# A change to a kernel

A Trainium2 kernel in raw Bass for eight cores. Each change is traced through the code before it is run; then its result is given, and at the end why.

## The inputs

From the reference program:

~~~python
D_MODEL = 1024
BATCH = 16
SEQ = 256
DEPTH = 1
DEC_BATCH = 2
DEC_SEQ = 1024
PAST_LEN = 512
GRID_W = 64
ML_HEADS = 4
ML_HEAD_DIM = D_MODEL // ML_HEADS
ML_WIDTH = ML_HEADS * ML_HEAD_DIM
DA_HEADS = 8
DA_HEAD_DIM = D_MODEL // (2 * DA_HEADS)
DA_V_DIM = 2 * DA_HEAD_DIM
DA_QK_WIDTH = 2 * DA_HEADS * DA_HEAD_DIM
DA_WIDTH = DA_HEADS * DA_V_DIM
D_FF = 2816
N_MOD = 9
N_GATE_COLS = 4 * ML_HEADS
CHUNK = 128
Q_BLOCK = 128
ROPE_BASE = 10000.0
EPS = 1e-6
IN_SIZES = (ML_WIDTH, ML_WIDTH, ML_WIDTH, ML_WIDTH, N_GATE_COLS,
            DA_QK_WIDTH, DA_QK_WIDTH, DA_WIDTH, D_MODEL, D_MODEL)
D_IN = 4 * ML_WIDTH + N_GATE_COLS + 2 * DA_QK_WIDTH + DA_WIDTH + 2 * D_MODEL
def setup_inputs(seed: int = 0) -> dict:
    key = jax.random.key(seed)
    ks = iter(jax.random.split(key, 48))
    nrm = lambda shape, s: jax.random.normal(next(ks), shape, jnp.float32) * s
    D, F = D_MODEL, D_FF
    i_b = nrm((DEPTH, 2, 1, ML_HEADS), 0.1)
    f_b = jnp.linspace(3.0, 6.0, ML_HEADS) + nrm((DEPTH, 2, 1, ML_HEADS), 0.1)
    return {
        'x_prompt': nrm((BATCH, SEQ, D), 1.0),
        'x_sample': nrm((DEC_BATCH, DEC_SEQ, D), 1.0),
        'c': nrm((DEC_BATCH, D), 1.0),
        'cache_k': nrm((DEC_BATCH, DEPTH, PAST_LEN, DA_HEADS, 2, DA_HEAD_DIM), 1.0),
        'cache_v': nrm((DEC_BATCH, DEPTH, PAST_LEN, DA_HEADS, DA_V_DIM), 1.0),
        'state_C': nrm((DEC_BATCH, DEPTH, 2, ML_HEADS, ML_HEAD_DIM, ML_HEAD_DIM), 0.05),
        'state_n': nrm((DEC_BATCH, DEPTH, 2, ML_HEADS, ML_HEAD_DIM), 0.1),
        'state_m': nrm((DEC_BATCH, DEPTH, 2, ML_HEADS), 1.0),
        'c_ctx': nrm((D,), 1.0),
        'w_ada': nrm((DEPTH, D, N_MOD * D), 0.5 * D ** -0.5),
        'b_ada': nrm((DEPTH, N_MOD * D), 0.02),
        'g_norm': 1.0 + nrm((DEPTH, 3, D), 0.05),
        'ffn1_w1': nrm((DEPTH, D, F), D ** -0.5),
        'ffn1_w3': nrm((DEPTH, D, F), D ** -0.5),
        'ffn1_w2': nrm((DEPTH, F, D), F ** -0.5),
        'ffn2_w1': nrm((DEPTH, D, F), D ** -0.5),
        'ffn2_w3': nrm((DEPTH, D, F), D ** -0.5),
        'ffn2_w2': nrm((DEPTH, F, D), F ** -0.5),
        'w_in': nrm((DEPTH, D, D_IN), D ** -0.5),
        'b_gate': jnp.concatenate([i_b, f_b], axis=2).reshape(DEPTH, N_GATE_COLS),
        'g_qn': 1.0 + nrm((DEPTH, DA_HEAD_DIM), 0.05),
        'g_kn': 1.0 + nrm((DEPTH, DA_HEAD_DIM), 0.05),
        'lam_q1': nrm((DEPTH, DA_HEAD_DIM), 0.1),
        'lam_k1': nrm((DEPTH, DA_HEAD_DIM), 0.1),
        'lam_q2': nrm((DEPTH, DA_HEAD_DIM), 0.1),
        'lam_k2': nrm((DEPTH, DA_HEAD_DIM), 0.1),
        'g_sub': 1.0 + nrm((DEPTH, DA_V_DIM), 0.05),
        'g_mh': 1.0 + nrm((DEPTH, ML_HEADS, ML_HEAD_DIM), 0.05),
        'w_br_m': nrm((DEPTH, ML_WIDTH, D), ML_WIDTH ** -0.5),
        'w_br_d': nrm((DEPTH, DA_WIDTH, D), DA_WIDTH ** -0.5),
        'w_out': nrm((DEPTH, D, D), D ** -0.5),
    }
~~~

## The kernel

This version passes the check below. Parts that the changes do not touch are left out, as marked.

~~~python
import math
from contextlib import ExitStack
import numpy as np
import concourse.bass as bass
import concourse.mybir as mybir
from concourse.bass_utils import run_bass_kernel_spmd
F32 = mybir.dt.float32
BF16 = mybir.dt.bfloat16
AF = mybir.ActivationFunctionType
ALU = mybir.AluOpType
AX = mybir.AxisListType
D = 1024
KC = 8
# ... lines 14 to 39 left out
def declare(nc):
    I, O = {}, {}
# ... lines 42 to 52 left out
    ):
        I[name] = nc.dram_tensor(name, list(shape), F32, kind="ExternalInput").ap()
# ... lines 55 to 57 left out
    ):
        O[name] = nc.dram_tensor(name, list(shape), F32, kind="ExternalOutput").ap()
    return I, O
def allocate(nc, st):
    T = NS()
    def sb(name, shape, dt=F32, stack=st):
        return stack.enter_context(nc.sbuf_tensor(name, list(shape), dt))
    T.ps = [st.enter_context(nc.psum_tensor("ps%d" % i, [128, 512], F32)) for i in range(6)]
    T.pst = [st.enter_context(nc.psum_tensor("pst%d" % i, [128, 1024], BF16)) for i in range(2)]
    for nm in ("idf", "onesf"):
        T.__setattr__(nm, sb(nm, [128, 128]))
    T.idb = sb("idb", [128, 128], BF16)
    T.onesb = sb("onesb", [128, 128], BF16)
    T.mneg = [sb("mneg%d" % d, [128, 128], BF16) for d in range(2)]
    T.eps = sb("epst", [128, 1])
    T.ring = [sb("wring%d" % i, [128, 4096], BF16) for i in range(4)]
    T.stage = [sb("stage%d" % i, [128, D]) for i in range(2)]
    T.sqb = [sb("nm_sqb%d" % i, [128, 1024], BF16) for i in range(4)]
    T.rstd = [sb("nm_rstd%d" % i, [128, 512]) for i in range(2)]
    T.hh = sb("hh", [128, 3, KC, 512], BF16)
    T.x0 = sb("x0", [128, KC, 512])
    T.x1 = sb("x1", [128, KC, 256])
    T.silu_c = sb("silu_c", [128, 16], BF16)
    T.craw = sb("craw", [128, 16])
    T.bada = sb("bada", [128, 72])
    T.gnorm = sb("gnorm", [128, 24])
    T.mods = sb("mods", [128, 72, 2])
    T.modA = sb("modA", [128, 3, KC, 2])
    T.modB = sb("modB", [128, 3, KC, 2])
    T.modG = sb("modG", [128, 3, KC, 2])
    T.perm = sb("a_perm", [128, 128], BF16)
    T.blk = sb("a_blk", [128, 128], BF16)
    T.arena = sb("arena", [128, 106176 // 4])
    def at(off, shape, dt=F32, parts=128):
        n = math.prod(shape)
        w = n if dt == F32 else n // 2
        v = T.arena[0:parts, off // 4:off // 4 + w]
        if dt != F32:
            v = v.bitcast(dt)
        if len(shape) == 1:
            return v
        names = " ".join("abc"[:len(shape)])
        return v.rearrange("p (%s) -> p %s" % (names, names), **dict(zip("abc", shape)))
# ... lines 101 to 109 stand in the diff
    T.mh = [NS(), NS()]
    for B, qk, tk in zip(T.mh, (24576, 43008), (30720, 64000)):
# ... lines 112 to 116 left out
    T.nu = [at(49152 + 512 * i, [256], BF16, 64) for i in range(3)]
    T.colo = at(50688, [7, 64])
    T.colx = at(52480, [7, 64])
    T.Cb = [at(54272 + 1032 * d, [2, 258], BF16) for d in range(2)]
    T.ibc = [at(56336 + 512 * d, [256], BF16) for d in range(2)]
    T.qi = [at(57360 + 1024 * d, [2, 256], BF16) for d in range(2)]
    T.C0 = [at(59408 + 2048 * d, [2, 256]) for d in range(2)]
    T.gmh = at(63504, [8])
    T.n0 = at(63536, [16])
    T.gb = at(63600, [2], F32, 64)
    T.m0s = at(63608, [1], F32, 64)
    T.g1 = at(63616, [12], F32, 64)
    T.nn = at(63664, [32])
    T.r4 = at(63792, [3, 8])
    T.ss = at(63888, [2, 8])
    T.wg = at(64000, [6, KC, 64], BF16)
    T.gmu = at(70144, [1 + 2 * 768], F32, 64)
    T.FX = [at(76296 + 5120 * i, [512 + 768], F32, 64) for i in range(3)]
    T.FO = [at(91656 + 1536 * i, [128 + 256], F32, 64) for i in range(3)]
    T.CO = [at(96264 + 2048 * i, [128 + 256 + 128], F32, 64) for i in range(3)]
    T.WX, T.WO = T.FX[1], T.FX[2]
    T.Dm = [at(76288 + 4608 * i, [6, 384], BF16) for i in range(2)]
    T.kw = [at(85504 + 2048 * u, [2, 2, 256], BF16) for u in range(2)]
    T.sT = [at(89600 + 1536 * u, [2, 384], BF16) for u in range(3)]
    T.h = at(94208, [3, 512])
    T.hn = at(100352, [3, 512], BF16)
    T.junk = at(103424, [256], BF16)
    T.tf = T.rstd
    T.Co = [T.stage[i // 2][:, (i % 2) * 512:(i % 2 + 1) * 512] for i in range(4)]
    T.kcol = [at(104416 + 64 * i, [16]) for i in range(2)]
    T.lamt = at(104544, [4, 64])
    T.lsc = at(105568, [4])
    T.gat = at(105584, [3])
    T.lnq = at(105596, [1])
    T.ra = at(105600, [3, 8])
    T.ss2 = at(105696, [2, 8])
    T.sq = {"q0": T.sqb[0][:, 0:512], "k0": T.sqb[0][:, 512:1024], "k1": T.sqb[1][:, 0:512], "k2": T.sqb[1][:, 512:1024],
            "q1": T.sqb[2][:, 0:256]}
    T.xg = {"q1": T.sqb[2][:, 256:512], "k1": T.sqb[3][:, 0:512], "k2": T.sqb[3][:, 512:1024]}
    T.vst = [at(30816 + 2048 * i, [2, 256]) for i in range(2)]
    T.xraw = [at(34912 + 2048 * i, [512]) for i in range(2)]
    T.v2 = [at(off, [12, 2, 130], BF16) for off in (24576, 43008)]
    T.qT = [at(off, [NOWN], BF16) for off in (39008, 40544)]
    T.kT = [at(off, [1536], BF16) for off in (94688, 82144)]
    T.attT = at(12288, [KC, NOWN], BF16)
    T.Es = at(49248, [2, 12, 256], BF16)
    T.Ep = [at(61536 + 2048 * u, [2, 2, 256], BF16) for u in range(2)]
    T.ckT = at(65632, [8, 512], BF16)
    T.cv = at(73824, [4, 8, 130], BF16)
    T.kn = [at(85216 + 2048 * i, [512]) for i in range(2)]
    T.o = at(89312, [3, 256])
    T.t = [at(92384 + 1024 * i, [256]) for i in range(2)]
    T.ob = at(97760, [3, 256], BF16)
    T.rs = {"q0": at(99296, [512]), "k0": at(101344, [512]), "q1": at(103392, [256])}
    T.cos, T.sin = T.stage
    T.ta, T.tb = T.rstd
    T.mgw = [at(off, [4096], BF16) for off in (24576, 32768, 61440, 69632)]
    T.wow = [at(off, [4096], BF16) for off in (77824, 86016)]
    T.t2 = at(40960, [512])
    T.yT = at(43008, [KC, NOWN], BF16)
    T.sg = [at(55296 + 2048 * i, [512]) for i in range(2)]
    T.t1 = at(59392, [512])
    T.w2f = at(61120, [4 * NFF * 256], BF16)
    return T
def semaphores(nc, st):
    S = NS()
    for nm in (
        "pconst", "vconst",
        "ad_in", "ad_si", "ada", "mod", "ad_mm", "ad_ev", "ad_tr", "ad_md",
        "nsq", "nss", "nrt", "nrx", "hh",
        "h1", "h3", "sil", "mul", "o", "res",
# ... lines 188 to 194 stand in the diff
        "g4", "sgm", "y", "wo", "x2",
        "yst",
# ... lines 197 to 200 left out
    S.xld = many("xld", 3)
    S.aw = many("awl", 2)
    S.wr = many("wr", 4)
    S.w2 = many("w2d", 4)
    S.mgw = many("mgw", 4)
    S.wow = many("wow", 2)
    S.nvs = many("nvs", 2)
    S.nks = many("nks", 2)
    S.cl = many("cl", 2)
    S.aw0 = many("aw0", 4)
    S.cst = many("cst", 4)
# ... lines 212 to 267 left out
def core_tokens(h):
    D = lambda u: [("D", u, h, 0), ("D", u, h, 1)]
    ST = lambda u: [("ST", u, h, 0), ("ST", u, h, 1)]
    return ([("PF", h, 0)] + D(0) + [("S", 0, h), ("KT", 0, h), ("PF", h, 1)] + D(1) + [("S", 1, h), ("AV", 0, h), ("KT", 1, h)]
            + ST(0) + [("SQ", 0, h)] + D(2) + [("IB", h, 0), ("IB", h, 1), ("S", 2, h), ("AV", 1, h)] + ST(1)
            + [("SQ", 1, h), ("AV", 2, h)])
def weave(core, fills):
# ... lines 275 to 278 left out
            k += 1
        out.append(t)
# ... lines 281 to 287 stand in the diff
    out = [q[0], kk[0], q[1], ("MS", h, "q0"), kk[1], ("MS", h, "k0"), kk[2], ("MS", h, "q1"), ("KC", h), v[0], ("PM", h, "q1"), v[1],
           ("PM", h, "k1"), v[2], ("PM", h, "k2")]
    return [t for t in out if t]
# ... lines 291 to 298 left out
def mixer_order():
    F = lambda us: [("F",) + u for u in us]
    o = [("F", "o", c, g) for c in range(8) for g in range(2)]
    out = o[:8] + [("GPX",), ("GPO",)] + o[8:] + F(of_head(0, "qkv")) + F(of_head(1, "qk")) + [("GTX",), ("GTO",)] + F(of_head(0, "x"))
    q0, k0, _ = attn_fills(0)
    first = [("F", "av", 0, i) for i in range(6)] + q0 + k0
    rest = [F(of_head(1, "vx")), F(of_head(2, "qkvx")), F(of_head(3, "qkvx")), first]
    for h in range(4):
        core = core_tokens(h)
        if h:
# ... lines 309 to 318 stand in the diff
DTOK = [t for t in ORDER if t[0] in ("PF", "ST", "AV")]
# ... lines 320 to 325 stand in the diff
SQTOK = [[t for t in FILLS if t[0] in ("aq", "ak") and (t[2] == 0) == p] for p in (False, True)]
QKTOK = [t for t in ORDER if t[0] == "PM" or t[0] == "MS" and t[2] != "q1"]
PVTOK = [t for t in FILLS if t[0] == "av" and t[2] < 2]
# ... lines 329 to 332 left out
def qk_count(h, kind):
    return QKTOK.index(("PM" if kind in ("q1", "k1", "k2") else "MS", h, kind)) + 1
def fill_engine(u):
    if u[0] == "av":
# ... lines 337 to 343 left out
    if u[0] == "v":
        return "A"
# ... lines 346 to 358 stand in the diff
    if u[0] == "ak":
        return 512 * u[2], 512
# ... lines 361 to 380 left out
        self.I, self.O = declare(nc)
        self.T = allocate(nc, st)
        self.S = semaphores(nc, st)
# ... lines 384 to 386 left out
def sp_program(k):
    nc, T, S, I, O = k.nc, k.T, k.S, k.I, k.O
    Y = nc.sync
    Y.dma_start(out=T.craw[:], in_=I["cv"]).then_inc(S.ad_in, 16)
    Y.dma_start(out=T.bada[:], in_=I["b_ada"]).then_inc(S.ad_in, 16)
    Y.dma_start(out=T.gnorm[:], in_=I["g_norm"]).then_inc(S.ad_in, 16)
    c0 = 0
    for g in range(3):
# ... lines 395 to 413 stand in the diff
            Y.dma_start(out=O["nm"][:, d, :], in_=T.g1[32 * d:32 * d + 8, 5:6]).then_inc(S.g_st, 16)
    for t in ORDER:
        if t[0] == "PF" and t[1] < 3:
            h, d = t[1], t[2]
            Y.wait_ge(S.xv, X_AT[t][1])
            Y.dma_start(out=T.C0[d][:], in_=I["sC"][d, h + 1].rearrange("(dc p) v -> p dc v", p=128)).then_inc(S.cl[d], 16)
        elif t[0] == "ST":
            u, h, d = t[1:]
            i = STTOK.index(t)
            e, n = X_AT[t]
# ... lines 424 to 430 stand in the diff
                Y.dma_start(out=T.cos[:], in_=I["rope"][0]).then_inc(S.a_rp, 16)
                Y.dma_start(out=T.sin[:], in_=I["rope"][1]).then_inc(S.a_rp, 16)
        elif t[0] == "F" and t[1] == "av" and t[3] < 2:
            p, u = t[2], t[3]
            Y.wait_ge(S.pv, FILL_AT[t[1:]][1])
            Y.dma_start(out=O["nv"][u * 256:(u + 1) * 256, p * 256:(p + 1) * 256].rearrange("(t p) c -> p t c", p=128),
                        in_=T.vst[u]).then_inc(S.nvs[u], 16)
        elif t[0] == "MS" and t[2] == "k0":
            h = t[1]
            Y.wait_ge(S.qk, qk_count(h, "k0"))
            Y.dma_start(out=O["nkT"][h], in_=T.kn[h % 2]).then_inc(S.nks[h % 2], 16)
    for oc in range(KC):
        Y.wait_ge(S.res, 48 + 2 * oc + 2)
        Y.dma_start(out=O["yT"][oc, :, 0:512], in_=T.x0[:, oc, :]).then_inc(S.yst, 16)
        Y.dma_start(out=O["yT"][oc, :, 512:768], in_=T.x1[:, oc, :]).then_inc(S.yst, 16)
    Y.wait_ge(S.yst, 16 * 16)
    for i in range(4):
        Y.wait_ge(S.cst[i], 64)
    Y.wait_ge(S.g_st, 48)
    for i in range(2):
        Y.wait_ge(S.nvs[i], 64)
        Y.wait_ge(S.nks[i], 64)
def pool_ffn_gate_load(k, run, w1, w3, cg):
    G, T, S = k.nc.gpsimd, k.T, k.S
# ... lines 455 to 458 left out
        G.dma_start(out=T.ring[slot][:, 0:KC * nc], in_=src[:, c0:c0 + KC * nc]).then_inc(S.wr[slot], 16)
def pool_ada_load(k, b):
    G, T, S = k.nc.gpsimd, k.T, k.S
    if b >= 6:
        G.wait_ge(S.ad_mm, b - 5)
    G.dma_start(out=T.aw[b % 2][:].rearrange("p k n -> p (k n)"), in_=k.I["w_ada"][b]).then_inc(S.aw[b % 2], 16)
def pool_ffn1_loads(k):
    G, T, S, I = k.nc.gpsimd, k.T, k.S, k.I
    ada = 4
    for cg in range(6):
# ... lines 469 to 474 left out
        if cg == 1 or cg == 4:
            for q in range(4):
                if cg == 4:
                    G.wait_ge(S.o, 6 * (q + 1))
                G.dma_start(out=T.w2[:, q * 2816:(q + 1) * 2816], in_=I["f1w2"][cg // 4, q]).then_inc(S.w2[q], 16)
# ... lines 480 to 482 left out
def pool_ffn2_loads(k):
    G, T, S, I = k.nc.gpsimd, k.T, k.S, k.I
    for cg in range(6):
# ... lines 486 to 490 left out
        if cg == 1:
            G.wait_ge(S.x2, 16)
            for q in range(4):
                G.dma_start(out=T.w2f[:, q * 5632:(q + 1) * 5632], in_=I["f2w2"][q]).then_inc(S.w2[q], 16)
def pool_ml_load(k, b):
    G, T, S = k.nc.gpsimd, k.T, k.S
# ... lines 497 to 501 left out
    G.dma_start(out=T.ring[slot][:], in_=k.I["w_ml"][b]).then_inc(S.wr[slot], 16)
def last_fill(b):
    return max(i for i, u in enumerate(FILLS) if block_of(u) == b)
def pool_mixer(k):
    nc, T, S, I = k.nc, k.T, k.S, k.I
    G = nc.gpsimd
    loads = {FILLS[last_fill(b - 4)]: b for b in range(4, 14)}
    for t in ORDER:
        kind = t[0]
        if kind == "F" and t[1:] == ("av", 0, 0):
            G.wait_ge(S.av, ATOK.index(("AV", 2, 2)) + 1)
            G.memset(T.v2[0][:, :, :, 128:130], 1.0).then_inc(S.a_one, 1)
        if kind == "TR" and t[1:] == (3, 1):
            G.wait_ge(S.xv, X_AT[t][1])
            G.wait_ge(S.av, 12)
# ... lines 517 to 519 left out
            G.dma_start(out=T.ckT.rearrange("p a b -> p (a b)"), in_=I["ckT"]).then_inc(S.a_ck, 16)
            G.dma_start(out=T.cv[:, :, :, 0:128].rearrange("p a b c -> p (a b) c"), in_=I["cvv"].rearrange("p (a c) -> p a c", c=128)).then_inc(S.a_ck, 16)
# ... lines 522 to 527 left out
        if kind == "F" and t[1] in ("aq", "ak") and t[3] == 0:
            part, h = t[1][1] + "0", t[2]
            G.wait_ge(S.pv, FILL_AT[t[1:]][1])
            if h:
                G.wait_ge(S.x, XTOK.index(("MS", h - 1, part)) + 1)
            x = T.xraw[part == "k0"]
            G.tensor_tensor(T.sq[part], x, x, ALU.mult).then_inc(S.sqp, 1)
        if kind == "MS" and t[2] == "k0":
            h = t[1]
            G.wait_ge(S.qk, qk_count(h, "k0"))
# ... lines 538 to 542 left out
def pool_program(k):
    nc, T, S, I = k.nc, k.T, k.S, k.I
    G, ch = nc.gpsimd, k.vp
# ... lines 546 to 551 left out
    G.affine_select(T.mneg[0][:], T.mneg[0][:], [[1, 128]], ALU.is_ge, NEG, base=0, channel_multiplier=-1).then_inc(S.pconst, 1)
    G.affine_select(T.mneg[1][:], T.mneg[1][:], [[-1, 128]], ALU.is_ge, NEG, base=0, channel_multiplier=1).then_inc(S.pconst, 1)
    for b in range(4):
# ... lines 555 to 566 stand in the diff
        G.memset(t[:, 0:128], 0.0)
    for t in T.CO:
        G.memset(t[:, 0:128], -3.0e38)
        inst = G.memset(t[:, 384:512], -3.0e38)
    inst.then_inc(S.g_pad, 1)
    pool_mixer(k)
    for j in range(4):
        slot, _ = RING[("mg", j)]
        G.wait_ge(S.pj, 1 + last_fill(10 + j))
        G.dma_start(out=T.ring[slot][:], in_=I["w_mg"][j]).then_inc(S.wr[slot], 16)
# ... lines 577 to 579 left out
    for j in range(4):
# ... lines 581 to 583 left out
        G.dma_start(out=T.mgw[j], in_=I["w_mg"][4 + j]).then_inc(S.mgw[j], 16)
    G.wait_ge(S.ob, 8)
    for og in range(2):
        G.dma_start(out=T.wow[og], in_=I["w_mg"][8 + og]).then_inc(S.wow[og], 16)
    pool_ffn2_loads(k)
def pe_norm(k, j, n):
    nc, T, S = k.nc, k.T, k.S
    E = nc.tensor
    ps = T.pst[j % 2][:].bitcast(F32)
    if j >= 2:
        E.wait_ge(S.nrt, j - 1)
    if j == 3:
        E.wait_ge(S.ad_md, 14)
# ... lines 597 to 602 left out
    T, S, E = k.T, k.S, k.nc.tensor
# ... lines 604 to 628 left out
    T, S, E = k.T, k.S, k.nc.tensor
    scv = T.silu_c[:].rearrange("p (w kc) -> p kc w", w=2)
    ps = T.pst[0][:].bitcast(F32)
# ... lines 632 to 638 left out
    T, S, E = k.T, k.S, k.nc.tensor
    ps = T.pst[1][:].bitcast(F32)
# ... lines 641 to 647 left out
    T, S, E = k.T, k.S, k.nc.tensor
# ... lines 649 to 694 left out
def pe_ffn2(k):
    T, S, E = k.T, k.S, k.nc.tensor
    g3 = T.gT.rearrange("p (f n) -> p f n", f=NFF)
    for i, (fc, g) in enumerate(F2SEQ):
# ... lines 699 to 702 left out
        if i in (0, 3):
            E.wait_ge(S.hh, 7 + i // 3)
        if i < 3:
            E.wait_ge(S.x2, 12 + 2 * i)
# ... lines 707 to 719 left out
    for n in range(16):
# ... lines 721 to 730 left out
        for fc in range(NFF):
            if n < 2 and fc == NFF - 1:
                E.wait_ge(S.mul, 66 + 42 + g + 1)
# ... lines 734 to 739 stand in the diff
    if i >= 2:
        e, n = X_AT[XTOK[i - 2]]
        E.wait_ge(S.xa if e == "A" else S.xv, n)
# ... lines 743 to 746 left out
def pe_fill(k, u):
# ... lines 748 to 753 left out
    else:
        E.wait_ge(S.res, 48)
        E.wait_ge(S.hh, 4 + n)
# ... lines 757 to 779 left out
def pe_gates_others(k):
    T, S, E = k.T, k.S, k.nc.tensor
    E.wait_ge(S.hh, 6)
    E.wait_ge(S.g_wg, 16)
# ... lines 784 to 802 left out
def pe_rows_out(k, out, r, t0, n, stop):
    T, E = k.T, k.nc.tensor
    for i in range(3):
        inst = E.matmul(out, T.idb[0:64, r:r + 1].to_broadcast([64, 128]), T.nu[i][:, t0:t0 + n], start=(i == 0), stop=stop and i == 2)
# ... lines 807 to 813 stand in the diff
        if kind == "F":
            pe_fill(k, t[1:])
# ... lines 816 to 837 left out
        elif kind == "S":
# ... lines 839 to 843 left out
            if i >= 1:
                E.wait_ge(S.sd, i)
# ... lines 846 to 863 left out
            inst.then_inc(S.x, 1)
        elif kind == "ST":
# ... lines 866 to 872 stand in the diff
                for st in range(2):
                    w = T.kw[u][:, d, st, dc * 128:(dc + 1) * 128]
                    E.matmul(ps[:, dc * 256:(dc + 1) * 256], w, B.vo[:, 2 * u + st, :], start=(st == 0), stop=(st == 1))
                    inst = E.matmul(den[:, dc:dc + 1], w, one, start=(st == 0), stop=(st == 1))
            inst.then_inc(S.x, 1)
        elif kind == "PF":
# ... lines 879 to 885 stand in the diff
            for dc in range(2):
                for f in range(6):
                    w = B.kx[:, d, f, dc * 128:(dc + 1) * 128]
                    E.matmul(ps[:, dc * 256:(dc + 1) * 256], w, B.vx[:, f, :], start=(f == 0), stop=(f == 5))
                    inst = E.matmul(den[:, dc:dc + 1], w, one, start=(f == 0), stop=(f == 5))
            inst.then_inc(S.x, 1)
        elif kind == "AV":
# ... lines 893 to 899 stand in the diff
                E.wait_ge(S.tf, i)
                E.wait_ge(S.nb, i)
            if u == 2:
                E.wait_ge(S.xv, X_AT[("PF", h, 1)][1])
                E.wait_ge(S.qi, 2 * h + 2)
            for d in range(2):
                for tt in (d, 1 - d):
# ... lines 907 to 909 left out
                    if u == 2:
                        parts += [(T.qi[d][:, dc, tt * 128:(tt + 1) * 128], T.Cb[d][:, dc, 0:256], T.Cb[d][:, dc, 256:257]) for dc in range(2)]
# ... lines 912 to 914 left out
            inst.then_inc(S.av, 1)
# ... lines 916 to 924 left out
        elif kind == "MS":
# ... lines 926 to 928 left out
            E.wait_ge(S.a_ck, 32)
            E.wait_ge(S.sqa if part == "q1" else S.sqp, sq_count(h, part))
            E.matmul(ps[:, 0:n], T.blk[:], T.sq[part], start=True, stop=True).then_inc(S.x, 1)
        elif kind == "PM":
# ... lines 933 to 935 left out
            E.wait_ge(S.a_ck, 32)
            E.wait_ge(S.pa, xg_count(h, part))
            E.matmul(ps[:, 0:n], T.perm[:], T.xg[part], start=True, stop=True).then_inc(S.x, 1)
        elif kind == "KC":
            h = t[1]
            ps = x_bank(k, t).bitcast(F32)
            E.wait_ge(S.sqa, sq_count(h, "k2"))
            for kt in range(8):
                inst = E.matmul(ps[:, 2 * kt:2 * kt + 2], T.sq["k1" if kt < 4 else "k2"][:, (kt % 4) * 128:(kt % 4 + 1) * 128],
                                T.blk[:, 0:128:64], start=True, stop=True)
            inst.then_inc(S.x, 1)
        elif kind == "SC":
            h, i = t[1:]
# ... lines 949 to 955 stand in the diff
            elif i == 2 or i == 4:
                E.wait_ge(S.qk, qk_count(h, "k1" if i == 2 else "k2"))
            if n == 6:
                E.wait_ge(S.a_ck, 64)
# ... lines 960 to 974 left out
        elif kind == "AO":
# ... lines 976 to 981 left out
            else:
                E.wait_ge(S.tf, len(ATOK))
                E.wait_ge(S.nb, len(ATOK))
                E.wait_ge(S.a_one, 3)
            E.wait_ge(S.pv, max(FILL_AT[f][1] for f in FILLS if f[0] == "av" and f[1] == p))
            if u < 2:
                E.wait_ge(S.vb, PVTOK.index(("av", p, u)) + 1)
# ... lines 989 to 1008 left out
def pe_merge_bank(k, p):
# ... lines 1010 to 1018 left out
    elif last[0] == "w":
        E.wait_ge(S.x2, 8 * last[1] + last[2] + 1)
# ... lines 1021 to 1153 left out
def act_attn_unit(k, u, ps):
# ... lines 1155 to 1157 left out
    A.wait_ge(S.a_in, 32)
    if h:
        A.wait_ge(S.qk, qk_count(h - 1, part))
        A.wait_ge(S.x, XTOK.index(("MS", h - 1, "q1") if part == "q1" else ("KC", h - 1)) + 1)
    A.activation(out=T.sq[part], in_=ps[:, 0:n], func=AF.Square).then_inc(S.sqa, 1)
    A.activation(out=T.xg[part], in_=ps[:, 0:n], func=AF.Copy, scale=T.gat[:, 0:1] if part == "q1" else T.gat[:, 1:2]).then_inc(S.pa, 1)
# ... lines 1164 to 1168 left out
def act_mixer(k):
    T, S, A = k.T, k.S, k.nc.scalar
    for t in ORDER:
# ... lines 1172 to 1175 left out
        elif kind == "GPX":
            A.wait_ge(S.nrx, 6)
            A.wait_ge(S.g_pad, 1)
# ... lines 1179 to 1187 left out
        elif kind == "GTX":
# ... lines 1189 to 1192 left out
            A.copy(T.colx[:].rearrange("p i r -> p (i r)"), T.pst[1][:].bitcast(F32)[:, 0:448]).then_inc(S.g_cx, 1)
        elif kind == "GTO":
            A.wait_ge(S.g_ao, 1)
            A.copy(T.WO[:, 0:256], T.CO[0][:, 128:384]).then_inc(S.g_wo, 1)
# ... lines 1197 to 1199 left out
            A.copy(T.WO[:, 768:896], T.g1[:, 3:4].to_broadcast([64, 128])).then_inc(S.g_wo, 1)
            A.wait_ge(S.g_to, 1)
            A.copy(T.colo[:].rearrange("p i r -> p (i r)"), T.pst[0][:].bitcast(F32)[:, 0:448]).then_inc(S.g_co, 1)
            A.wait_ge(S.g_co, 1)
            A.wait_ge(S.g_cx, 1)
        elif kind == "D":
# ... lines 1206 to 1208 left out
            A.wait_ge(S.x, XTOK.index(t) + 1)
            if h >= 2:
                A.wait_ge(S.sd, STOK.index(("S", u, h - 2)) + 1)
            A.activation(out=T.Dm[h % 2][:, 2 * u + d, 0:256], in_=ps[:, 0:256], func=AF.Exp, bias=T.colo[:, d, r:r + 1])
            A.activation(out=T.Dm[h % 2][:, 2 * u + d, 256:384], in_=ps[:, 256:384], func=AF.Exp, bias=T.colo[:, 1 - d, r:r + 1]).then_inc(S.xa, 1)
        elif kind == "IB":
            h, d = t[1:]
            ps = T.pst[XTOK.index(t) % 2][:].bitcast(F32)
            r = row(2, h, d)
            A.wait_ge(S.x, XTOK.index(t) + 1)
            if h:
                A.wait_ge(S.qi, 2 * (h - 1) + d + 1)
# ... lines 1221 to 1227 stand in the diff
        elif kind == "AV":
            u, h = t[1:]
            i = ATOK.index(t)
# ... lines 1231 to 1235 left out
        elif kind == "SQ":
            u, h = t[1:]
            A.wait_ge(S.nb, ATOK.index(("AV", u, h)) + 1)
# ... lines 1239 to 1249 left out
        elif kind == "MS":
            h, part = t[1:]
            n = T.sq[part].shape[-1]
            A.wait_ge(S.x, XTOK.index(t) + 1)
            if h:
                A.wait_ge(S.qk, qk_count(h - 1, part))
            A.activation(out=T.rs[part], in_=T.pst[XTOK.index(t) % 2][:].bitcast(F32)[:, 0:n], func=AF.Ln, scale=1.0 / 64.0,
                         bias=T.eps[:, 0:1]).then_inc(S.xa, 1)
            A.wait_ge(S.xa, X_AT[t][1])
# ... lines 1259 to 1262 left out
        elif kind == "KC":
            h = t[1]
            A.wait_ge(S.x, XTOK.index(t) + 1)
            A.activation(out=T.kcol[h % 2], in_=T.pst[XTOK.index(t) % 2][:].bitcast(F32)[:, 0:16], func=AF.Ln, scale=1.0 / 64.0,
                         bias=T.eps[:, 0:1]).then_inc(S.xa, 1)
            A.wait_ge(S.xa, X_AT[t][1])
            k.va.inc(A.activation(out=T.kcol[h % 2], in_=T.kcol[h % 2], func=AF.Exp, scale=-0.5))
            k.va.wait()
        elif kind == "SC":
# ... lines 1272 to 1275 left out
            if SCTOK.index(t) == 0:
                A.wait_ge(S.xv, X_AT[("TR", 3, 1)][1])
# ... lines 1278 to 1495 left out
def dve_fill(k, u):
# ... lines 1497 to 1500 left out
    if u[0] == "av":
# ... lines 1502 to 1505 left out
        if i < 2:
            if p:
                V.wait_ge(S.nvs[i], 16 * p)
                V.wait_ge(S.vb, PVTOK.index(("av", p - 1, i)) + 1)
# ... lines 1510 to 1514 left out
    if u[0] in ("aq", "ak"):
# ... lines 1516 to 1519 left out
        V.tensor_copy(T.xraw[part == "k0"], ps[:]).then_inc(S.pv, 1)
        return
    if u[1] >= 2:
        V.wait_ge(S.av, ATOK.index(("AV", 2, u[1] - 2)) + 1)
# ... lines 1524 to 1531 left out
            V.tensor_scalar(B.kx[:, d, f, :], ps[:, 0:256], T.colx[:, f, row(2, h, d):row(2, h, d) + 1], None, ALU.mult)
        inst = V.tensor_copy(B.vx[:, f, :], ps[:, 256:512])
    inst.then_inc(S.pv, 1)
def dve_mixer(k):
    T, S, V, ch = k.T, k.S, k.nc.vector, k.vv
    den = T.ps[5]
    V.wait_ge(S.g_in, 80)
    V.wait_ge(S.g_pad, 1)
    V.tensor_scalar(T.g1[:, 0:1], T.gb[:, 1:2], -1.0, None, ALU.mult).then_inc(S.g_nb, 1)
    V.wait_ge(S.a_in, 32)
    ch.inc(V.memset(T.lnq, math.log(0.125)))
    for i in range(2):
        ch.inc(V.tensor_tensor(T.lamt[:, 2 * i], T.lamt[:, 2 * i], T.lamt[:, 2 * i + 1], ALU.mult))
    ch.inc(V.tensor_scalar(T.gat[:, 2:3], T.gat[:, 2:3], 1.0 - LAM_INIT, None, ALU.mult))
    ch.wait()
    V.tensor_reduce(T.lsc[:, 0:2], T.lamt[:, 0:4:2, :], AX.X, ALU.add).then_inc(S.a_lam, 1)
    for t in ORDER:
        kind = t[0]
        if kind == "F":
# ... lines 1551 to 1564 left out
        elif kind == "S":
# ... lines 1566 to 1568 left out
            V.wait_ge(S.xa, X_AT[("D", u, h, 1)][1])
            if h:
                V.wait_ge(S.av, ATOK.index(("AV", u, h - 1)) + 1)
# ... lines 1572 to 1576 left out
            inst.then_inc(S.sd, 1)
        elif kind == "KT":
            u, h = t[1:]
            ps = T.pst[XTOK.index(t) % 2][:]
            V.wait_ge(S.x, XTOK.index(t) + 1)
            if h:
                V.wait_ge(S.x, XTOK.index(("ST", u, h - 1, 1)) + 1)
            for d in range(2):
                r = row(u, h, d)
# ... lines 1586 to 1596 stand in the diff
            V.wait_ge(S.cl[d], 16 * (h + 1))
            if h:
                V.wait_ge(S.av, ATOK.index(("AV", 2, h - 1)) + 1)
            r = row(2, h, d)
            dec = T.colx[:, 6, r:r + 1]
            c = (d * 4 + h) * 2
            V.scalar_tensor_tensor(out=T.Cb[d][:, :, 256], in0=T.n0[:, c:c + 2], scalar=dec, in1=den[:, 0:2],
                                   op0=ALU.mult, op1=ALU.add).then_inc(S.dn, 1)
            V.scalar_tensor_tensor(out=T.Cb[d][:, :, 0:256], in0=T.C0[d][:], scalar=dec,
                                   in1=T.pst[XTOK.index(t) % 2][:].bitcast(F32).rearrange("p (c v) -> p c v", c=2),
                                   op0=ALU.mult, op1=ALU.add).then_inc(S.xv, 1)
        elif kind == "IB":
            h, d = t[1:]
            e, n = X_AT[t]
            V.wait_ge(S.xa, n)
            if h:
                V.wait_ge(S.av, ATOK.index(("AV", 2, h - 1)) + 1)
# ... lines 1614 to 1616 left out
        elif kind == "AV":
            u, h = t[1:]
            i = ATOK.index(t)
            V.wait_ge(S.av, i + 1)
            em = T.colo[:, 2:4, :].rearrange("p t (d r) -> p d t r", d=2)[:, :, :, 4 * u + h]
            r4 = T.r4[:, u, 4:8].rearrange("p (d t) -> p d t", d=2)
            t4 = T.r4[:, u, 0:4].rearrange("p (d t) -> p d t", d=2)
            dv = den[:, 0:4].rearrange("p (d t) -> p d t", d=2)
# ... lines 1625 to 1631 stand in the diff
            if h:
                V.wait_ge(S.hn, h)
# ... lines 1634 to 1638 left out
        elif kind == "HN":
            h = t[1]
            V.wait_ge(S.hr, h + 1)
            if h:
                V.wait_ge(S.x, XTOK.index(("TR", h - 1, 1)) + 1)
# ... lines 1644 to 1647 left out
        elif kind == "TR":
            h, dc = t[1:]
            V.wait_ge(S.x, XTOK.index(t) + 1)
            V.wait_ge(S.pa, max(FILL_AT[f][1] for f in FILLS if f[0] == "o"))
            c = 2 * h + dc
            V.scalar_tensor_tensor(out=T.hmT[:, c, :], in0=T.pst[XTOK.index(t) % 2][:, 0:768], scalar=T.gmh[:, c:c + 1],
                                   in1=T.sgoT[:, c, :], op0=ALU.mult, op1=ALU.mult).then_inc(S.xv, 1)
# ... lines 1655 to 1672 left out
        elif kind == "PM":
# ... lines 1674 to 1676 left out
            V.wait_ge(S.x, XTOK.index(t) + 1)
            V.wait_ge(S.a_rp, 32)
            V.wait_ge(S.qk, QKTOK.index(t))
            V.tensor_tensor(T.tb[:, 0:n], T.pst[XTOK.index(t) % 2][:].bitcast(F32)[:, 0:n], T.sin[:, c0:c0 + n], ALU.mult).then_inc(S.xv, 1)
            V.wait_ge(S.pa, xg_count(h, part))
            ch.inc(V.tensor_tensor(T.ta[:, 0:n], T.xg[part], T.cos[:, c0:c0 + n], ALU.mult))
            V.wait_ge(S.xv, X_AT[t][1])
# ... lines 1684 to 1686 left out
            if part == "q1":
                ch.inc(V.tensor_tensor(T.ta[:, 0:n], T.ta[:, 0:n], T.tb[:, 0:n], ALU.add))
                ch.wait()
                V.wait_ge(S.rs, MSTOK.index(("MS", h, "q1")) + 1)
                V.tensor_tensor(T.qT[h % 2][:, 512:768], T.ta[:, 0:n], T.rs["q1"], ALU.mult).then_inc(S.qk, 1)
# ... lines 1692 to 1818 left out
def attention_constants():
    perm = np.zeros((128, 128), np.float32)
# ... lines 1821 to 1824 left out
    blk = np.kron(np.eye(2, dtype=np.float32), np.ones((64, 64), np.float32))
# ... lines 1826 to 1832 left out
def mixer_weights(w, b):
# ... lines 1834 to 1840 left out
    wg = np.zeros((128, 3, 2, KC, 64), np.float32)
# ... lines 1842 to 1857 left out
def make_in_maps(inp):
    f = lambda a: np.ascontiguousarray(np.asarray(a, dtype=np.float32))
    xp, xs = f(inp["x_prompt"]), f(inp["x_sample"])
    shared = dict(
# ... lines 1862 to 1869 left out
        g_att=np.ascontiguousarray(np.stack([np.tile(f(inp["g_qn"][0]), 2), np.tile(f(inp["g_kn"][0]), 2), f(inp["g_sub"][0])], axis=1)),
        aconst=attention_constants(),
        lamv=f(np.stack([inp["lam_q1"][0], inp["lam_k1"][0], inp["lam_q2"][0], inp["lam_k2"][0]])),
# ... lines 1873 to 1903 left out
def kernel(**inputs):
# ... lines 1905 to 1915 left out
    nn = np.zeros((16, 1, 2, 4, 256), np.float32)
# ... lines 1917 to 1929 left out
~~~

## The check

Each version is built for the chip and then run in the instruction-level simulator with its race detector on. The run must end, and the outputs must be finite and agree with the reference within bounds. A version can fail by a data race, a semaphore race, a deadlock, NaN or inf, wrong values, a read of memory that it has not written, or a refusal by the build. The simulator fills memory that was never written with NaN and refuses most reads of bytes that still belong to an earlier tile. The race detector takes semaphore waits and drains, with what follows from them, as order. Queue order serves between TensorE's matmuls and transposes, except in the row-tile case below; on another engine it does not order a compute instruction's write after an earlier compute instruction's read, whatever the distance. It also counts as data races, when nothing orders them, two engines on one PSUM bank and 32-partition quadrant, reads included; two matmuls from different row tiles of one tiling mode into one bank and quadrant; and two Pool instructions in which different Q7 cores both read or both write the same 16 partitions, the cores being counted from each operand's start partition. A wait on an engine's compute instruction covers its earlier compute instructions. Most reads of SBUF or PSUM bytes last written under another tensor's name are refused, padding included.

## Change 1, to the kernel above

~~~diff
--- before.py
+++ after.py
@@ -101,9 +101,9 @@
     T.gT = at(0, [NFF * 768], BF16)
     T.sil = [at(33792 + 2048 * i, [512]) for i in range(2)]
     T.w2 = at(37888, [NFF * 512], BF16)
-    T.x1b = at(60416, [KC, 256])
-    T.x2 = at(68608, [KC, 512])
-    T.aw = [at(84992 + 8192 * i, [KC, 512], BF16) for i in range(2)]
+    T.aw = [at(60416 + 8192 * i, [KC, 512], BF16) for i in range(2)]
+    T.x1b = at(76800, [KC, 256])
+    T.x2 = at(84992, [KC, 512])
     T.arow = [t[0:2, 0:512] for t in T.stage]
     T.hmT = at(0, [KC, NOWN], BF16)
     T.sgoT = at(12288, [KC, NOWN], BF16)
@@ -188,7 +188,7 @@
         "g_in", "g_wg", "g_pad", "g_nb", "gp", "g_ex", "g_ax", "g_wx", "g_lo", "g_ao", "g_wo", "g_nu", "g_tx", "g_to", "g_cx", "g_co",
         "g_st",
         "pj", "pa", "pv",
-        "x", "xa", "xv", "dn", "s", "sd",
+        "x", "xa", "xv", "dn", "dna", "s", "sd",
         "qi",
         "av", "rr", "tf", "nb", "hr", "hn",
         "a_in", "a_rp", "a_ck", "a_one", "a_lam", "a_lame", "sqa", "sqp", "sa", "sr", "rs", "qk", "kb", "vb", "sc", "ex", "ao", "od", "ar", "ob",
@@ -281,7 +281,7 @@
     return out + fills[k:]
 def attn_fills(h):
     return ([("F", "aq", h, g) for g in range(2)], [("F", "ak", h, g) for g in range(3)],
-            [("F", "av", (h + 1) // 2, i) for i in ((0, 1, 2) if h % 2 else (3, 4, 5)) if h < 7 and h > 0])
+            [("F", "av", (h + 1) // 2, i) for i in {1: (3, 4), 2: (5,), 0: (), 7: ()}.get(h, (0, 1, 2) if h % 2 else (3, 4, 5))])
 def attn_stream(h):
     q, kk, v = attn_fills(h)
     v = v + [None] * 3
@@ -309,10 +309,19 @@
             core = core[:3] + [("HN", h - 1)] + core[3:6] + [("TR", h - 1, 0)] + core[6:8] + [("TR", h - 1, 1)] + core[8:]
         out += weave(core, rest[h])
         out.append(("SQ", 2, h))
-    out += [("HN", 3), ("TR", 3, 0), ("TR", 3, 1)] + [t for t in attn_stream(0) if t[0] != "F"]
+    v = [("F", "av", 1, i) for i in range(3)]
+    out += [("HN", 3), v[0], v[1], ("TR", 3, 0), ("TR", 3, 1), ("MS", 0, "q0"), ("MS", 0, "k0"), v[2], ("MS", 0, "q1"), ("KC", 0),
+            ("PM", 0, "q1"), ("PM", 0, "k1"), ("PM", 0, "k2")]
     for h in range(8):
         out += weave(attn_core(h), attn_stream(h + 1) if h < 7 else [])
     return out + [("SA", 2, 7), ("HA", 7), ("TA", 7)]
+def counted(tokens, engine):
+    n, out = {"A": 0, "V": 0}, {}
+    for t in tokens:
+        e = engine(t)
+        n[e] += 1
+        out[t] = (e, n[e])
+    return out
 ORDER = mixer_order()
 FILLS = [t[1:] for t in ORDER if t[0] == "F"]
 XTOK = [t for t in ORDER if t[0] in ("D", "IB", "KT", "PF", "ST", "TR", "MS", "PM", "KC", "TA")]
@@ -320,6 +329,7 @@
 STOK = [t for t in ORDER if t[0] == "S"]
 ATOK = [t for t in ORDER if t[0] == "AV"]
 STTOK = [t for t in ORDER if t[0] == "ST"]
+DN_AT = counted(DTOK, lambda t: "A" if t[0] == "ST" else "V")
 SCTOK = [t for t in ORDER if t[0] == "SC"]
 AOTOK = [t for t in ORDER if t[0] == "AO"]
 MSTOK = [t for t in ORDER if t[0] == "MS"]
@@ -346,13 +356,6 @@
     return "A" if u[2] % 2 else "V"
 def x_engine(t):
     return "A" if t[0] in ("D", "IB", "ST", "MS", "KC") else "V"
-def counted(tokens, engine):
-    n, out = {"A": 0, "V": 0}, {}
-    for t in tokens:
-        e = engine(t)
-        n[e] += 1
-        out[t] = (e, n[e])
-    return out
 FILL_AT = counted(FILLS, fill_engine)
 X_AT = counted(XTOK, x_engine)
 def unit_tokens(u):
@@ -395,19 +398,18 @@
         for x, o, n in xpieces(T, g, False):
             Y.dma_start(out=x[:].rearrange("p k n -> p (k n)"), in_=I["xT"][:, c0:c0 + KC * n]).then_inc(S.xld[g], 16)
             c0 += KC * n
-    Y.wait_ge(S.hh, 6)
-    Y.wait_ge(S.ad_md, 14)
-    Y.wait_ge(S.g_pad, 1)
+    Y.dma_start(out=T.gat, in_=I["g_att"]).then_inc(S.a_in, 16)
+    Y.dma_start(out=T.lamt.rearrange("p a b -> p (a b)"), in_=I["lamv"].rearrange("a b -> (a b)").partition_broadcast(128)).then_inc(S.a_in, 16)
+    Y.wait_ge(S.ad_mm, 14)
     Y.dma_start(out=T.gb[:], in_=I["b_gate"]).then_inc(S.g_in, 16)
     with nc.allow_non_contiguous_dma(reason="tiny state_m load"):
         Y.dma_start(out=T.m0s[:], in_=I["sm"]).then_inc(S.g_in, 16)
     Y.dma_start(out=T.gmu[:], in_=I["mu"]).then_inc(S.g_in, 16)
     Y.dma_start(out=T.gmh[:], in_=I["g_mh"]).then_inc(S.g_in, 16)
     Y.dma_start(out=T.n0[:], in_=I["sn"]).then_inc(S.g_in, 16)
+    Y.wait_ge(S.o, 48)
     for d in range(2):
         Y.dma_start(out=T.C0[d][:], in_=I["sC"][d, 0].rearrange("(dc p) v -> p dc v", p=128)).then_inc(S.cl[d], 16)
-    Y.dma_start(out=T.gat, in_=I["g_att"]).then_inc(S.a_in, 16)
-    Y.dma_start(out=T.lamt.rearrange("p a b -> p (a b)"), in_=I["lamv"].rearrange("a b -> (a b)").partition_broadcast(128)).then_inc(S.a_in, 16)
     Y.wait_ge(S.g_ao, 1)
     with nc.allow_non_contiguous_dma(reason="tiny state_m store"):
         for d in range(2):
@@ -424,7 +426,7 @@
             Y.wait_ge(S.xa, n)
             Y.dma_start(out=O["nC"][u, d, h].rearrange("(dc p) v -> p dc v", p=128), in_=T.Co[i % 4].rearrange("p (c v) -> p c v", c=2)).then_inc(S.cst[i % 4], 16)
             if t == STTOK[-1]:
-                Y.wait_ge(S.dn, DTOK.index(t) + 1)
+                Y.wait_ge(S.dna, DN_AT[t][1])
                 Y.dma_start(out=O["nnT"], in_=T.nn[:]).then_inc(S.g_st, 16)
                 for j in range(4):
                     Y.wait_ge(S.cst[j], 64)
@@ -555,12 +557,14 @@
         G.dma_start(out=T.gT[:, b * 4096:(b + 1) * 4096], in_=I["w_ada"][b]).then_inc(S.aw0[b], 16)
     pool_ffn1_loads(k)
     for b in range(4):
+        if b == 2:
+            G.wait_ge(S.ad_mm, 14)
+            G.dma_start(out=T.wg.rearrange("p a b c -> p (a b c)"), in_=I["w_gate"]).then_inc(S.g_wg, 16)
         pool_ml_load(k, b)
+    G.dma_start(out=T.perm[:], in_=I["aconst"][:, 0:128]).then_inc(S.a_ck, 16)
+    G.dma_start(out=T.blk[:], in_=I["aconst"][:, 128:256]).then_inc(S.a_ck, 16)
     G.wait_ge(S.hh, 6)
     G.wait_ge(S.ad_md, 14)
-    G.dma_start(out=T.perm[:], in_=I["aconst"][:, 0:128]).then_inc(S.a_ck, 16)
-    G.dma_start(out=T.blk[:], in_=I["aconst"][:, 128:256]).then_inc(S.a_ck, 16)
-    G.dma_start(out=T.wg.rearrange("p a b c -> p (a b c)"), in_=I["w_gate"]).then_inc(S.g_wg, 16)
     for t in T.FX:
         G.memset(t[:, 0:512], 0.0)
     for t in T.FO:
@@ -734,6 +738,12 @@
             inst = E.matmul(T.ps[n % 6][:, 0:w], wv[:, fc, (oc % 2) * 128:(oc % 2 + 1) * 128],
                             g3[:, fc, g * 512:g * 512 + w], start=(fc == 0), stop=(fc == NFF - 1))
         inst.then_inc(S.o, 1)
+def den_bank(k, t):
+    i = DTOK.index(t)
+    if i:
+        e, n = DN_AT[DTOK[i - 1]]
+        k.nc.tensor.wait_ge(k.S.dna if e == "A" else k.S.dn, n)
+    return k.T.ps[5]
 def x_bank(k, t):
     T, S, E = k.T, k.S, k.nc.tensor
     i = XTOK.index(t)
@@ -807,7 +817,6 @@
     return inst
 def pe_mixer(k):
     T, S, E = k.T, k.S, k.nc.tensor
-    den = T.ps[5]
     one = T.onesb[:, 0:1]
     for t in ORDER:
         kind = t[0]
@@ -866,7 +875,7 @@
             u, h, d = t[1:]
             ps = x_bank(k, t).bitcast(F32)
             B = T.mh[h % 2]
-            E.wait_ge(S.dn, DTOK.index(t))
+            den = den_bank(k, t)
             E.wait_ge(S.xv, X_AT[("KT", u, h)][1])
             E.wait_ge(S.pa, max(FILL_AT[f][1] for f in of_head(h, "v")))
             for dc in range(2):
@@ -879,7 +888,7 @@
             h, d = t[1:]
             ps = x_bank(k, t).bitcast(F32)
             B = T.mh[h % 2]
-            E.wait_ge(S.dn, DTOK.index(t))
+            den = den_bank(k, t)
             if d == 0:
                 for eng, sem in (("A", S.pa), ("V", S.pv)):
                     E.wait_ge(sem, max(FILL_AT[f][1] for f in of_head(h, "x") if FILL_AT[f][0] == eng))
@@ -893,7 +902,7 @@
             u, h = t[1:]
             i = ATOK.index(t)
             B = T.mh[h % 2]
-            E.wait_ge(S.dn, DTOK.index(t))
+            den = den_bank(k, t)
             E.wait_ge(S.sd, STOK.index(("S", u, h)) + 1)
             E.wait_ge(S.pa, max(FILL_AT[f][1] for f in of_head(h, "v")))
             if i:
@@ -949,7 +958,8 @@
             n = SCTOK.index(t)
             if n == 0:
                 E.wait_ge(S.sd, len(STOK))
-                E.wait_ge(S.dn, len(DTOK))
+                E.wait_ge(S.dna, DN_AT[STTOK[-1]][1])
+                E.wait_ge(S.dn, DN_AT[ATOK[-1]][1])
             if i == 0:
                 E.wait_ge(S.qk, qk_count(h, "q0"))
                 E.wait_ge(S.kb, h + 1)
@@ -1221,7 +1231,10 @@
             A.activation(out=T.ibc[d][:], in_=ps[:, 0:256], func=AF.Exp, bias=T.colo[:, 6, r:r + 1]).then_inc(S.xa, 1)
         elif kind == "ST":
             i = STTOK.index(t)
+            u, h, d = t[1:]
             A.wait_ge(S.x, XTOK.index(t) + 1)
+            c = ((u * 2 + d) * 4 + h) * 2
+            A.copy(T.nn[:, c:c + 2], T.ps[5][:, 0:2]).then_inc(S.dna, 1)
             if i >= 4:
                 A.wait_ge(S.cst[i % 4], 16 * (i // 4))
             A.copy(T.Co[i % 4], T.pst[XTOK.index(t) % 2][:].bitcast(F32)).then_inc(S.xa, 1)
@@ -1586,11 +1599,6 @@
                 for st in range(2):
                     inst = V.tensor_scalar(T.kw[u][:, d, st, :], ps[:, st * 256:(st + 1) * 256], T.colo[:, 4 + st, r:r + 1], None, ALU.mult)
             inst.then_inc(S.xv, 1)
-        elif kind == "ST":
-            u, h, d = t[1:]
-            V.wait_ge(S.x, XTOK.index(t) + 1)
-            c = ((u * 2 + d) * 4 + h) * 2
-            V.tensor_copy(T.nn[:, c:c + 2], den[:, 0:2]).then_inc(S.dn, 1)
         elif kind == "PF":
             h, d = t[1:]
             V.wait_ge(S.x, XTOK.index(t) + 1)
@@ -1625,7 +1633,7 @@
             ch.inc(V.tensor_tensor(t4, dv, em, ALU.max))
             ch.wait()
             V.scalar_tensor_tensor(out=t4, in0=dv, scalar=-1.0, in1=t4, op0=ALU.mult, op1=ALU.max).then_inc(S.dn, 1)
-            V.wait_ge(S.dn, DTOK.index(t) + 1)
+            V.wait_ge(S.dn, DN_AT[t][1])
             V.reciprocal(T.r4[:, u, 4:8], T.r4[:, u, 0:4]).then_inc(S.rr, 1)
             V.wait_ge(S.rr, i + 1)
             V.wait_ge(S.tf, i + 1)
~~~

### Trace

1. Hunks in order.
   - Arena: `aw` moves to 60416..76800, `x1b` to 76800..84992, `x2` to 84992..101376.
   - New semaphore `dna`.
   - `attn_fills`: av pair 1 is split as (3,4) for h=1 and (5,) for h=2. Its fills 0..2 move to `mixer_order`, around `TR` of head 3.
   - `counted` moves up, and `DN_AT` is added over DTOK.
   - SP: `gat` and `lamt` load first, the gate loads wait on `ad_mm` 14, and `C0` waits on `o` 48.
   - The SP `nnT` store waits on `dna`.
   - Pool: `wg` loads before ring block 2, and `perm`/`blk` load before the `hh` wait.
   - PE: `den_bank` replaces the three `dn` waits, and SC waits on both counters.
   - The `nn` copy from ps[5] moves from Vector to Scalar. The Vector AV wait uses `DN_AT`.

2. Arena bytes. `aw` is 2 x 8192 from 60416, ending at 76800. `x1b` takes 8·256·4 = 8192, ending at 84992. `x2` takes 16384, ending at 101376. `w2` ends at 37888 + 22528 = 60416. The three buffers share no byte with each other, with `w2`, with `sil` or with `gT`.

3. Does any early gate load hit live bytes? `gmh` 63504, `n0` 63536, `gb` 63600, `m0s` 63608 and `wg` 64000..70144 lie in `aw`. `gmu` is 1537·4 = 6148 bytes from 70144 and ends at 76292, still below `x1b`. So only `aw` must be dead.
   - `if b >= 6: G.wait_ge(S.ad_mm, b - 5)` means block 4 gives count 1. Blocks 4..17 (9216/512 = 18 blocks, four of them in `gT`) give 14.
   - The count comes from the PE's reads of `aw`, and the PE had waited for those DMAs. `Y.wait_ge(S.ad_mm, 14)` and the Pool's copy of it close this.

4. `C0` occupies 59408..63504: 1008 bytes in `w2`, the rest in `aw[0]`. Is `o` 48 the last reader of `w2`? A quarter is 2816 columns, and the second half's loads step by `6 * (q + 1)`, so a half has 24 units and two halves have 48. This agrees with the `res` total of 48 that ffn2 starts from. The tail of `w2` is therefore free, and `ad_mm` was waited earlier on the same queue.

5. `lamt` 104544..105568 and `gat` 105584..105596 start beyond 101376, and nothing printed for ffn1 touches them. Loading them at the start is harmless.

6. The waits removed from SP were `hh` 6, `ad_md` 14 and `g_pad`. Who relied on `g_in` or `a_in` to carry them? `dve_mixer` waits on `g_in` 80 and then `g_pad` 1 itself. `act_mixer` at GPX waits on `nrx` 6 and `g_pad` 1. The gate matmuls wait on `hh` 6 and `g_wg`. The Pool memsets of FX/FO/CO (76296..102408) now cover all of `x1b` and `x2` up to 101376. They still stand after `G.wait_ge(S.hh, 6)`, the same event that formerly released `x1b` and `x2` to `wg` and FX. The 504 bytes of FX[0] inside `aw[1]` follow `ad_mm` 14 on the Pool queue. No consumer is left without its own wait.

7. Can the Pool's new wait deadlock? All ada loads belong to `pool_ffn1_loads`, and the older code waited on `ad_md` 14 a few lines later. The PE's ada matmuls need no ring block of the mixer. `perm` and `blk` are separate tensors and are still the first two `a_ck` increments in Pool order.

8. Fill order. The av pair 1 tokens are 0,1,2 before the attention, 3,4 in stream 1 and 5 in stream 2: six, each once. `v + [None] * 3` keeps the three indexes valid. The explicit MS/KC/PM list equals the non-F part of `attn_stream(0)`. PVTOK keeps its order (0,0),(0,1),(1,0),(1,1). Pair 1 is first used by heads 2 and 3, after stream 2.

9. Do the earlier av fills overwrite live data? `v2[1]` is 43008..49248, over head 3's q/k and the first 96 bytes of `nu[0]`. Vector meets `("AV", 2, 3)` before the fills and there does `V.wait_ge(S.av, i + 1)` with i = 11. The PE finishes matmuls in program order, so all its reads of q, k and `nu` are past. Vector's own read of q for `qi` is ordered too, since the PE's AV waits on `S.qi`. On Scalar, `("SQ", 2, 3)` precedes the fills and waits on `nb` of AV(2,3), which follows the same AV. Pool is reached through `pv`. The guards inside the av branch and its engine choice are left out.

10. `vst` reuse: av(1,0) waits on `nvs[0]` 16 and on `vb` of (0,0). SP reaches the av(0,0) store earlier in ORDER. Ahead of it in ORDER stand ST and PF waits, whose producers precede it too. No cycle appears. `Pool` memsets of columns 128:130 of `v2` use other bytes than the fills.

11. ps[5] hand-over. For head 0 DTOK runs PF0, PF1, AV0, ST(0,0), ST(0,1), AV1, ST(1,0), ST(1,1), AV2.
    - PF0 has i = 0 and no wait. PF1 waits on `dn` 1, AV0 on `dn` 2, and ST(0,0) on `dn` 3.
    - ST(0,1) waits on `dna` 1, and AV1 on `dna` 2. ST(1,0) waits on `dn` 4, and AV2 on `dna` 4.
    - Head 1's PF0 waits on `dn` 5.

    Each writer waits for the reader just before it, and that reader's writer had waited for the one before, so the chain covers all.

12. Can Scalar and Vector touch ps[5] at once? The skill's PSUM page says any two engines in one bank and quadrant collide, reads included. Scalar reads after `S.x` of the ST, whose matmuls followed Vector's `dn`. Vector's next read follows a matmul that waited on `dna`. AV's second read of `den` carries the `dn` increment, and the first precedes it through `ch.wait()`. No overlap remains.

13. Scalar's copy writes `nn` 63664..63792 as fp32 from PSUM to SBUF, which is a legal operand pair. It stands before the `cst` wait, so `dna` does not wait on SP. The last ST is A-count 16, and SP waits for it before `nnT`. The removed Vector block held one `x` wait. KT has its own ST wait for `kw`, PF and TR wait on their own `x`, and the Vector AV waits on `av`. `V.wait_ge(S.dn, DN_AT[t][1])` matches the V-only count. AV's need for `Cb` column 256 is met by `xv` of PF(h,1), a later instruction on Vector.

14. SC at n = 0 waits on the last ST through `dna` and the last AV through `dn`. Nothing in DTOK follows AV(2,3), so both counters are complete there.

15. Weighing. No printed line yields a race, cycle or wrong byte. The riskiest new access is the early write of `v2[1]` over head 3's q/k, closed by `V.wait_ge(S.av, i + 1)` at AV(2,3). Next is Scalar's read of ps[5], closed by `den_bank`. The residual risk is in unseen lines: the av fill guards and any other `dn` wait. The forecast is a pass.

Verdict before the run: it passes the check (chance of passing: 83 in 100).

### Result

The version passed the check. It also gave the right result on a Trainium2 chip.

## Why change 1 passed

A near version failed with a data race:

~~~text
PsumBankConflict: PSUM bank conflict (core 0): DVE READ(ps5) and the earlier PE WRITE(ps5) both use PSUM bank 5, partitions 0-31, and nothing orders them: the earlier instruction is PE instruction #2554 and engine DVE is only synchronized with PE instructions through #2534.
Prior Instruction I-3368 :  PE Matmult out=[dt.float32@ps5_set+25:[[512, 128], [1, 1]]] in=[dt.bfloat16@onesb_set:[[128, 128], [1, 1]], dt.bfloat16@arena_set+43136:[[53088, 128], [1, 128]]] start_tensor_calc=False stop_tensor_calc=True tile_size=(128, 128) tile_position=(0, 0)  update:S[x]++1
[cut]
~~~

From that version to this one (the hunks that bear on the fault; 6 others are left out):

~~~diff
--- before.py
+++ after.py
@@ -323,4 +330,5 @@
 ATOK = [t for t in ORDER if t[0] == "AV"]
 STTOK = [t for t in ORDER if t[0] == "ST"]
+DN_AT = counted(DTOK, lambda t: "A" if t[0] == "ST" else "V")
 SCTOK = [t for t in ORDER if t[0] == "SC"]
 AOTOK = [t for t in ORDER if t[0] == "AO"]
@@ -738,12 +739,10 @@
                             g3[:, fc, g * 512:g * 512 + w], start=(fc == 0), stop=(fc == NFF - 1))
         inst.then_inc(S.o, 1)
-def den_at(k, t):
+def den_bank(k, t):
     i = DTOK.index(t)
-    return k.T.ps[5][:, 8 * (i % 4):8 * (i % 4) + 8]
-def pe_den(k, t):
-    i = DTOK.index(t)
-    if i >= 4:
-        k.nc.tensor.wait_ge(k.S.dn, i - 3)
-    return den_at(k, t)
+    if i:
+        e, n = DN_AT[DTOK[i - 1]]
+        k.nc.tensor.wait_ge(k.S.dna if e == "A" else k.S.dn, n)
+    return k.T.ps[5]
 def x_bank(k, t):
     T, S, E = k.T, k.S, k.nc.tensor
@@ -877,5 +876,5 @@
             ps = x_bank(k, t).bitcast(F32)
             B = T.mh[h % 2]
-            den = pe_den(k, t)
+            den = den_bank(k, t)
             E.wait_ge(S.xv, X_AT[("KT", u, h)][1])
             E.wait_ge(S.pa, max(FILL_AT[f][1] for f in of_head(h, "v")))
@@ -890,5 +889,5 @@
             ps = x_bank(k, t).bitcast(F32)
             B = T.mh[h % 2]
-            den = pe_den(k, t)
+            den = den_bank(k, t)
             if d == 0:
                 for eng, sem in (("A", S.pa), ("V", S.pv)):
@@ -904,5 +903,5 @@
             i = ATOK.index(t)
             B = T.mh[h % 2]
-            den = pe_den(k, t)
+            den = den_bank(k, t)
             E.wait_ge(S.sd, STOK.index(("S", u, h)) + 1)
             E.wait_ge(S.pa, max(FILL_AT[f][1] for f in of_head(h, "v")))
@@ -1232,5 +1232,8 @@
         elif kind == "ST":
             i = STTOK.index(t)
+            u, h, d = t[1:]
             A.wait_ge(S.x, XTOK.index(t) + 1)
+            c = ((u * 2 + d) * 4 + h) * 2
+            A.copy(T.nn[:, c:c + 2], T.ps[5][:, 0:2]).then_inc(S.dna, 1)
             if i >= 4:
                 A.wait_ge(S.cst[i % 4], 16 * (i // 4))
@@ -1596,9 +1600,4 @@
                     inst = V.tensor_scalar(T.kw[u][:, d, st, :], ps[:, st * 256:(st + 1) * 256], T.colo[:, 4 + st, r:r + 1], None, ALU.mult)
             inst.then_inc(S.xv, 1)
-        elif kind == "ST":
-            u, h, d = t[1:]
-            V.wait_ge(S.x, XTOK.index(t) + 1)
-            c = ((u * 2 + d) * 4 + h) * 2
-            V.tensor_copy(T.nn[:, c:c + 2], den_at(k, t)[:, 0:2]).then_inc(S.dn, 1)
         elif kind == "PF":
             h, d = t[1:]
@@ -1610,5 +1609,5 @@
             dec = T.colx[:, 6, r:r + 1]
             c = (d * 4 + h) * 2
-            V.scalar_tensor_tensor(out=T.Cb[d][:, :, 256], in0=T.n0[:, c:c + 2], scalar=dec, in1=den_at(k, t)[:, 0:2],
+            V.scalar_tensor_tensor(out=T.Cb[d][:, :, 256], in0=T.n0[:, c:c + 2], scalar=dec, in1=den[:, 0:2],
                                    op0=ALU.mult, op1=ALU.add).then_inc(S.dn, 1)
             V.scalar_tensor_tensor(out=T.Cb[d][:, :, 0:256], in0=T.C0[d][:], scalar=dec,
@@ -1631,9 +1630,9 @@
             r4 = T.r4[:, u, 4:8].rearrange("p (d t) -> p d t", d=2)
             t4 = T.r4[:, u, 0:4].rearrange("p (d t) -> p d t", d=2)
-            dv = den_at(k, t)[:, 0:4].rearrange("p (d t) -> p d t", d=2)
+            dv = den[:, 0:4].rearrange("p (d t) -> p d t", d=2)
             ch.inc(V.tensor_tensor(t4, dv, em, ALU.max))
             ch.wait()
             V.scalar_tensor_tensor(out=t4, in0=dv, scalar=-1.0, in1=t4, op0=ALU.mult, op1=ALU.max).then_inc(S.dn, 1)
-            V.wait_ge(S.dn, DTOK.index(t) + 1)
+            V.wait_ge(S.dn, DN_AT[t][1])
             V.reciprocal(T.r4[:, u, 4:8], T.r4[:, u, 0:4]).then_inc(S.rr, 1)
             V.wait_ge(S.rr, i + 1)
~~~

Likeliest break: ps[5], the single bank that PE writes and that Vector, and now for the `nn` copy also Scalar, reads. `den_bank` makes every writer wait for the reader of the preceding DTOK entry, on `dna` or `dn` according to `DN_AT`. ST(0,0,0), i = 3, waits for `dn` 3, which is AV(0,0)'s second read. Scalar's copy waits for `S.x` of its ST, and the next writer waits for its `dna`.

The near version cut the bank into four 8-column slots, `8 * (i % 4)`, and waited only `if i >= 4`, for `dn` i - 3. The message's write is at column 25 = 8·3 + 1. Its operand, 43136 bf16 elements, is kw[0] (42752) plus 384: d = 0, st = 1, dc = 1. That fits ST(0,0,0) with i = 3, which had no wait on `dn`. The Vector read is not identified; likely it is AV(0,0) in slot 2.

The deciding rule is bank × quadrant, not address: disjoint columns still collide. The message names only the bank and partitions 0-31, and the Trainium skill's PSUM page states the rule, reads included. The near version on a chip: not run.

The trace in hindsight. Steps 11 and 12 decided it; their counts (`dn` 3, 4, 5 and `dna` 1, 2, 4) recount correctly.

Step 6 is false in "now cover all of x1b and x2": the FX, FO and CO buffers span that range, but the memsets write only `t[:, 0:512]` of 1280 columns, `t[:, 0:128]` of 384, and two 128-column ends of 512. The `hh` 6 wait before them still closes the reuse.

Step 7 is false in "All ada loads belong to `pool_ffn1_loads`": `pool_program` issues the loads into `gT` itself, just before that call. All still stand ahead of the new wait.

Step 13 is false in "`dna` does not wait on SP": from the sixth ST on, the `cst` wait of the ST before it stands ahead of the copy on Scalar's queue. The run ended, so no deadlock came of it.

Steps 3, 4, 6 and 9 partly rest on left-out lines: the ada matmuls, the `o` count, the gate consumers and the av guards. The pass settles those doubts for the check, and the chip run gave the right result.

To carry over. When readers of a shared PSUM bank are split into column slots or moved to another engine, check that each PE write is ordered after the last reader of any column in that bank and quadrant, for instance by a wait on the semaphore that reader now increments.
